# A change to a kernel

A Trainium2 kernel in Tile. Each change is traced through the code before it is run; then its result is given, and at the end why.

## The inputs

From the reference program:

~~~python
D_MODEL = 1024
BATCH = 1
SEQ = 1024
DEPTH = 2
N_MIXERS = 2
N_A_LAYERS = (DEPTH + 1) // 2
N_B_LAYERS = DEPTH // 2
RMS_EPS = 1e-6
LRU_WIDTH = D_MODEL
LRU_HEADS = 4
LRU_BLOCK = LRU_WIDTH // LRU_HEADS
CONV_WIDTH = 4
LRU_C = 8.0
RWKV_HEAD = 64
RWKV_HEADS = D_MODEL // RWKV_HEAD
DECAY_LORA = 64
AAA_LORA = 64
GATE_LORA = 128
RWKV_GN_EPS = 64e-5
MEM_LEN = 256
MEM_HEADS = 4
MEM_HEAD_DIM = D_MODEL // MEM_HEADS
D_FF = 4 * D_MODEL
kernel_name = "hybrid_rglru_rwkv7_memxattn"
~~~

The reference program's inputs, by name, type and shape:

~~~text
x: float32 [1, 1024, 1024]
mem: float32 [1, 256, 1024]
ln_gains: float32 [2, 6, 1024]
mem_norm: float32 [1024]
a_conv_w: float32 [1, 4, 1024]
a_conv_b: float32 [1, 1024]
a_w_in: float32 [1, 1024, 2048]
a_b_in: float32 [1, 2048]
a_gate_w: float32 [1, 2, 4, 256, 256]
a_gate_b: float32 [1, 2, 4, 256]
a_lambda: float32 [1, 1024]
a_w_out: float32 [1, 1024, 1024]
a_b_out: float32 [1, 1024]
b_mu: float32 [1, 6, 1024]
b_w_rkv: float32 [1, 3, 1024, 1024]
b_w0: float32 [1, 1024]
b_w1: float32 [1, 1024, 64]
b_w2: float32 [1, 64, 1024]
b_a0: float32 [1, 1024]
b_a1: float32 [1, 1024, 64]
b_a2: float32 [1, 64, 1024]
b_g1: float32 [1, 1024, 128]
b_g2: float32 [1, 128, 1024]
b_k_k: float32 [1, 1024]
b_k_a: float32 [1, 1024]
b_r_k: float32 [1, 16, 64]
b_gn_g: float32 [1, 1024]
b_gn_b: float32 [1, 1024]
b_w_o: float32 [1, 1024, 1024]
c_w_q: float32 [2, 1024, 1024]
c_w_kv: float32 [2, 1024, 2048]
c_w_o: float32 [2, 1024, 1024]
m_w_up: float32 [2, 1024, 4096]
m_w_down: float32 [2, 4096, 1024]
~~~

## The kernel

This version passes the check below. Parts that the changes do not touch are left out, as marked.

~~~python
from contextlib import ExitStack
import concourse.bass as bass
import concourse.tile as tile
from concourse import mybir
from concourse.masks import make_identity
F32 = mybir.dt.float32
F32R = mybir.dt.float32r
AF = mybir.ActivationFunctionType
ALU = mybir.AluOpType
AX = mybir.AxisListType
PSUM = bass.MemoryType.PSUM
DRAM = bass.MemoryType.DRAM
BUFS = {"u": 45}
LATE = 2
FETCH = (0, 2)
HALVES = 6
START = (1, 2, 2)
UP = (2, 2)
DOWN = (2, 2)
DSUMS = {"t1": ((0, 0), (0, 1), (0, 0)), "t2": ((0, 0), (1, 1), (0, 0)),
         "t3": ((0, 1), (1, 1), (0, 1)), "t4": ((1, 0), (1, 0), (0, 0))}
ROOM = {"w": 2}
D = 1024
KT = 8
EPS = 1e-6
class Nothing:
    def __getattr__(self, name):
        return self
    def __getitem__(self, key):
        return self
    def __call__(self, *a, **k):
        return self
    def __iter__(self):
        return iter([self, self])
class Net:
    def __init__(self, ctx, tc, I, plan=None):
        self.rec = plan is None
        self.plan = [] if self.rec else plan
        self.taken = self.loaded = self.split_done = 0
        self.raws, self.parts, self.rows = {}, {}, {}
        self.later, self.between = [], []
        self.depth, self.ahead = 2, 3
        self.I = I
        self.n = 0
        if self.rec:
            self.tc = self.nc = self.ctx = Nothing()
            ctx = tc = Nothing()
        else:
            self.tc, self.nc, self.ctx = tc, tc.nc, ctx
        self.cpool = ctx.enter_context(tc.tile_pool(name="cp", bufs=1))
        self.up = ctx.enter_context(tc.tile_pool(name="up", bufs=1))
        self.zp = ctx.enter_context(tc.tile_pool(name="zp", bufs=1))
        self.sp = ctx.enter_context(tc.tile_pool(name="sp", bufs=24))
        self.pstack = None
        self.psum_layout(4, 0)
        self.dp = ctx.enter_context(tc.tile_pool(name="dp", bufs=1, space=DRAM))
        nc = self.nc
        self.ident = self.const([128, 128], "ident")
        if not self.rec:
            make_identity(nc, self.ident)
        self.nhalf = self.const([128, 16], "nhalf")
        nc.gpsimd.memset(self.nhalf, -0.5)
        self.mem = [self.unit() for _ in range(2)]
        for i, t in enumerate(self.mem):
            nc.sync.dma_start(t, I["mem"][0, i * 128:i * 128 + 128, :])
        self.cols()
        self.cols_fill(nc.scalar, 128)
    def pin(self, ins):
        return self.tc.keep_in_program_order(ins)
    def nm(self, s):
        self.n += 1
        return f"{s}{self.n}"
    def const(self, shape, name):
        return self.cpool.tile(shape, F32, name=name, tag=name)
    def unit(self, dt=F32, tag="u"):
        return self.up.tile([128, 1024], dt, name=self.nm(tag), tag=tag, bufs=BUFS[tag])
    def half_big(self, shape, dt=F32):
        return self.zp.tile([128] + shape, dt, name=self.nm("z"), tag="z", bufs=2)
    def big(self, shape=(8, 512)):
        return [self.half_big(list(shape)) for _ in range(2)]
    def small(self, n=4):
        return self.sp.tile([128, 4], F32, name=self.nm("s"), tag="s")[:, :n]
    def psum_layout(self, two, one):
        if self.rec:
            self.pp = self.pq = Nothing()
            return
        if self.pstack is not None:
            self.pstack.close()
        self.pstack = self.ctx.enter_context(ExitStack())
        pool = lambda n, b: self.pstack.enter_context(self.tc.tile_pool(name=self.nm(n), bufs=b, space=PSUM))
        self.pp = pool("pp", two) if two else None
        self.pq = pool("pq", one) if one else None
    def psum(self):
        return self.pp.tile([128, 1024], F32, name=self.nm("p"), tag="p")
    def bank(self):
        return self.pq.tile([128, 512], F32, name=self.nm("q"), tag="q")
    def dram(self, shape, dt=F32):
        n = self.nm("d")
        return self.dp.tile(shape, dt, name=n, tag=n)
    def cols(self):
        nc, I = self.nc, self.I
        self.col_rows = rows = []
        self.coli = {}
        pos = 0
        self.colt = self.const([128, 328], "colt")
        def add(name, ap, n):
            nonlocal pos
            rows.append((ap.rearrange("a (k p) -> (a k) p", p=128), pos, n * 8))
            self.coli[name] = pos
            pos += n * 8
# ... lines 111 to 126 left out
    def cols_fill(self, queue, upto):
        nc = self.nc
        t = self.unit()
        start = self.col_rows[0][1]
        o = 0
        while self.col_rows and self.col_rows[0][1] + self.col_rows[0][2] <= upto:
            ap, pos, n = self.col_rows.pop(0)
            queue.dma_start(t[o:o + n, 0:128], ap)
            o += n
        p = self.part()
        nc.tensor.transpose(p[:, :o], t[:o, 0:128], self.ident[:o, :o])
        nc.vector.tensor_copy(self.colt[:, start:start + o], p[:, :o])
    def col(self, name, k):
        i = self.coli[name] + k
        return self.colt[:, i:i + 1]
    def colv(self, name, n=8):
        i = self.coli[name]
        return self.colt[:, i:i + n]
    def bcast(self, row):
        t = self.unit()
        self.nc.sync.dma_start(t, row.partition_broadcast(128))
        return t
    def split(self, src, h=None, l=None, view=None, eng=None):
        h = self.unit(F32R) if h is None else h
        l = self.unit(F32R) if l is None else l
        hv, lv = (h, l) if view is None else (view(h), view(l))
        self.nc.scalar.copy(hv, src)
        (eng or self.nc.vector).tensor_tensor(lv, src, hv, ALU.subtract)
        return h, l
    def load(self, desc):
# ... lines 157 to 193 left out
    def take(self, desc):
        if self.rec:
            self.plan.append(desc)
            return Nothing() if desc[0] in "dab" else (Nothing(), Nothing())
# ... lines 198 to 204 left out
        self.advance(i)
        return self.parts.pop(i)
    def within(self, i, j, room):
        return j < len(self.plan) and sum(ROOM.get(e[0], 1) for e in self.plan[i + 1:j + 1]) <= room
    def advance(self, i):
        while self.split_done < self.loaded and self.within(i, self.split_done, self.depth):
            j = self.split_done
            raw = self.raws.pop(j)
            kind = self.plan[j][0]
            if kind == "w":
# ... lines 215 to 224 left out
    def part(self):
        return self.bank() if self.pq is not None else self.psum()[:, 0:512]
    def halves(self):
        if self.pq is not None:
            return [self.bank() for _ in range(2)]
        p = self.psum()
        return [p[:, 0:512], p[:, 512:1024]]
    def wf(self, w, f):
        return self.take(("f", w[:, f * 128:f * 128 + 128]))
    def wk(self, rows):
        return self.take(("k", rows if isinstance(rows, list) else [rows]))
    def mm3(self, o, a, b, first, last, **kw):
        ah, al = a
        bh, bl = b
        mm = self.nc.tensor.matmul
        mm(o, ah, bh, start=first, stop=False, **kw)
        mm(o, ah, bl, start=False, stop=False, **kw)
        mm(o, al, bh, start=False, stop=last, **kw)
    def rstd(self, src, junk, n=D, eps=EPS, ss=None):
        nc = self.nc
        if ss is None:
            ss = self.small(1)
            nc.scalar.activation(junk, src, AF.Square, accum_out=ss)
        v = self.small(1)
        nc.gpsimd.tensor_scalar(v, ss, 1.0 / n, eps, ALU.mult, ALU.add)
        r = self.small(1)
        nc.gpsimd.tensor_tensor(r, v, self.nhalf[:, :1], ALU.pow)
        return r
    def prenorm_tile(self, x):
        o = self.unit()
        r = self.rstd(x, o)
        self.nc.vector.tensor_scalar(o, x, r, None, ALU.mult)
        return o
    def half(self, n=512, tiles=None):
        m = 1024 // n
        c = KT // m
        tiles = [self.unit(F32R) for _ in range(2 * c)] if tiles is None else tiles
        h, l = tiles[:c], tiles[c:]
        at = lambda t, k: t[k // m][:, (k % m) * n:(k % m) * n + n]
        return [(at(h, k), at(l, k)) for k in range(KT)]
    def transpose_in(self, xs, g, raw=None, dst=None):
# ... lines 266 to 268 left out
        for k in range(KT):
# ... lines 270 to 276 left out
            nc.scalar.activation(h, o, AF.Copy, scale=gc)
            if raw is not None:
                nc.scalar.activation(raw(k), o, AF.Copy, scale=gc)
            if raw is not None and k % 2:
                nc.gpsimd.tensor_tensor(l, raw(k), h, ALU.subtract)
            else:
                nc.vector.scalar_tensor_tensor(l, o, gc, h, ALU.mult, ALU.subtract)
        return dst
    def combine_in(self, xs, hf, g, B):
# ... lines 286 to 296 left out
        def parts(name, ts, big=False):
            if big:
                z = self.half_big([4, 1024], F32R)
                st = [z[:, i, :] for i in range(4)]
            else:
                st = [self.unit(F32R) for _ in range(4)]
            for i, t in enumerate(ts):
                self.split(t, st[i], st[2 + i])
            at = lambda o, k: st[o + k // 2][:, (k % 2) * 512:(k % 2) * 512 + 512]
            B[name] = [(at(0, k), at(2, k)) for k in range(4)]
        r = lambda h, j: [raw[h, 2 * j + i] for i in range(2)]
        if hf == 0:
            parts("b11", r(0, 0), True)
# ... lines 310 to 326 left out
    def combine_w(self, two, first):
# ... lines 328 to 330 left out
        s, t = self.unit(), self.unit()
        sub = lambda o, x, y: nc.gpsimd.tensor_tensor(o, x, y, ALU.subtract)
        nc.gpsimd.tensor_tensor(s[:, a], f1[:, a], f1[:, b], ALU.add)
        sub(s[:, b], s[:, a], f0[:, a])
# ... lines 335 to 344 left out
    def combine_d(self, name, g):
        f = self.rows[g]
        if name in DSUMS:
            o, x, y = DSUMS[name]
            for i in range(2):
                self.nc.gpsimd.tensor_tensor(f[o][i], f[x][i], f[y][i], ALU.subtract)
            return [self.split(f[o][0]), self.split(f[o][1], eng=self.nc.gpsimd)]
        return [self.split(t) for t in f[{"b11": (0, 0), "b21": (1, 0), "b22": (1, 1)}[name]]]
    def product(self, o, a, b, first, last):
        h, l = a
        for k in range(4):
            ks = slice(k * 128, k * 128 + 128)
            self.mm3(o, (h[:, ks], l[:, ks]), b[k], first and k == 0, last and k == 3, skip_group_check=True)
    def cphase(self, w, n, B, func, evac, ahead=2):
        nc = self.nc
        a, b = slice(0, 512), slice(512, 1024)
        st = {}
        def begin(i):
            two, first = self.take(("w", w, i))
            h, l = first
            x, z = self.part(), self.part()
            c0, c1 = self.unit(), self.unit()
            self.product(x, (h[:, a], l[:, a]), B["b11"], True, False)
            nc.scalar.copy(c0[:, a], x)
            self.product(z, (h[:, b], l[:, b]), B["b21"], True, True)
            nc.vector.tensor_add(c0[:, a], c0[:, a], z)
            st[i] = x, c0, c1, two, first
        def finish(i):
            x, c0, c1, two, first = st[i]
            st[i] = x, [], c0, c1, self.combine_w(two, first)
        def p6(x, y, c0, c1, A):
            self.product(x, A["s2"], B["t2"], False, False)
            nc.scalar.copy(c0[:, b], x)
        def p5(x, y, c0, c1, A):
            y.append(self.part())
            self.product(y[0], A["s1"], B["t1"], True, False)
            nc.scalar.copy(c1[:, b], y[0])
        def p7(x, y, c0, c1, A):
            self.product(x, A["s3"], B["t3"], False, False)
            nc.vector.tensor_add(c1[:, b], c1[:, b], x)
        def p3(x, y, c0, c1, A):
            self.product(y[0], A["s4"], B["b22"], False, True)
            nc.vector.tensor_add(c0[:, b], c0[:, b], y[0])
        def p4(x, y, c0, c1, A):
            self.product(x, A["a22"], B["t4"], False, True)
            nc.scalar.activation(c1[:, a], x, func)
        def end(i):
            c0, c1 = st.pop(i)[2:4]
            nc.scalar.activation(c0, c0, func)
            nc.scalar.activation(c1[:, b], c1[:, b], func)
            behind.append(evac(i, c0, c1))
        behind = []
        def rest():
            while behind:
                behind.pop(0)()
        def together(two, mid=lambda: None):
            for i in two:
                if i == n - 1:
                    self.depth, self.ahead = 0, 0
                begin(i)
                finish(i)
            mid()
            for step in (p5, p6, p7, p3, p4):
                for i in two:
                    step(*st[i])
            for i in two:
                end(i)
# ... lines 412 to 438 left out
    def tile_of(self, z):
        return lambda tt: z[tt // 4][:, :, (tt % 4) * 128:(tt % 4) * 128 + 128]
    def tphase(self, rows, z, post):
        zs = {}
        def zsplit(tt):
            if tt < 8:
                zs[tt] = self.split(z(tt), view=lambda t: t.rearrange("p (k t) -> p k t", t=128))
# ... lines 446 to 459 left out
    def catch_up(self):
        while self.later:
            self.later.pop(0)()
    def tail(self, grow, xsrc, xdst, nextg, raw=None, last=False, combine=False):
        nc = self.nc
        gb = self.bcast(grow)
# ... lines 466 to 468 left out
        def turn(xs, hf):
            if combine:
                return self.combine_in(xs, hf, nextg, xt)
            xt.append(self.transpose_in(xs, nextg, None if raw is None else (lambda k: raw[hf][:, k, :])))
        todo, held = {}, {}
        def fetch(tt):
            if tt < 8 and tt not in held:
                held[tt] = self.unit()
                nc.sync.dma_start(held[tt], xsrc[tt * 128:tt * 128 + 128, :])
# ... lines 478 to 498 left out
                def third():
                    nc.vector.tensor_scalar(o, x, rn, None, ALU.mult)
                    st["xs"].append(o)
                    if tt % 4 == 3:
                        self.later.append(lambda xs=st["xs"]: turn(xs, tt // 4))
                        st["xs"] = []
                todo[tt, 2] = third
            todo[tt, 1] = second
        def post(tt, src, ss=None):
            self.catch_up()
            first(tt, src, ss)
            for t, n in ((tt - 1, 1), (tt - 2, 2)) + (((tt, 1), (tt - 1, 2), (tt, 2)) if tt == 7 or mlp and tt == 3 else ()):
                if (t, n) in todo:
                    todo.pop((t, n))()
        return post, xt
    def head(self, x, g, raw=None, beside=(0, 0)):
        xt = []
        ts = [self.unit() for _ in range(8)]
        for i, t in enumerate(ts):
            self.nc.sync.dma_start(t, x[i * 128:i * 128 + 128, :])
        for hf in range(2):
            xs = [self.prenorm_tile(t) for t in ts[hf * 4:hf * 4 + 4]]
            self.memkv(0, beside[hf])
            xt.append(self.transpose_in(xs, g, None if raw is None else (lambda k: raw[hf][:, k, :])))
        return xt
    def lncol(self, layer, i):
        return self.coli["ln"] + (layer * 6 + i) * 8
# ... lines 526 to 540 left out
    def rglru(self, xt, post):
# ... lines 542 to 547 left out
        def u_head(hd):
            def evac(f, p):
                k = f - 8
                u = self.unit()
                nc.scalar.activation(u, p, AF.Identity, bias=self.col("b_in", f))
                c = self.unit()
                cw = lambda tap: self.col("conv_w", tap * 8 + k)
                nc.vector.tensor_scalar(c, u, cw(3), self.col("conv_b", k), ALU.mult, ALU.add)
                for s in (1, 2, 3):
                    nc.vector.scalar_tensor_tensor(c[:, s:], u[:, :1024 - s], cw(3 - s), c[:, s:], ALU.mult, ALU.add)
                conv[k] = (c, *self.split(c))
            self.fphase(w_in, [8 + 2 * hd, 9 + 2 * hd], xt, evac)
# ... lines 560 to 592 left out
        def y_tiles(fs):
            def evac(f, p):
                y = self.unit()
                nc.scalar.activation(y, p, AF.Gelu_apprx_tanh, bias=self.col("b_in", f))
                ys[f] = y
            self.fphase(w_in, fs, xt, evac)
        def mix(f):
            y, h = ys.pop(f), hs.pop(f)
            for hf in range(2):
                s = slice(hf * 512, hf * 512 + 512)
                nc.vector.tensor_mul(z[hf][:, f, :], y[:, s], h[:, s])
# ... lines 604 to 608 left out
        for f in range(4, 8):
            y_tiles([f])
            mix(f)
        bb = self.bcast(I["a_b_out"][0])
        def post_b(tt, p):
            t = self.unit()
            nc.vector.tensor_add(t, p, bb)
            post(tt, t)
        w = I["a_w_out"][0]
        self.tphase([w[k * 128:k * 128 + 128, :] for k in range(KT)], self.tile_of(z), post_b)
    def memory(self):
        nc, I = self.nc, self.I
        ts = self.mem
        self.mtd = self.dram([4, 128, 1024])
        self.kvd = [self.dram([8, 128, 512]) for _ in range(2)]
        self.kv_done = [0, 0]
        self.kv_store = None
        tiles = [self.unit(F32R) for _ in range(4)]
        self.mt = self.half(256, tiles)
        self.transpose_in([self.prenorm_tile(t) for t in ts], self.coli["mem_norm"], dst=self.mt)
        self.mt_tiles = tiles
    def memory_out(self):
        for i, t in enumerate(self.mt_tiles):
            self.pin(self.nc.sync.dma_start(self.mtd[i], t.bitcast(F32)))
    def memory_again(self):
        tiles = [self.unit(F32R) for _ in range(4)]
        for i, t in enumerate(tiles):
            self.nc.gpsimd.dma_start(t, self.mtd[i])
        self.mt = self.half(256, tiles)
    def memkv(self, layer, n):
        nc, w = self.nc, self.I["c_w_kv"][layer]
        for i in range(self.kv_done[layer], self.kv_done[layer] + n):
# ... lines 641 to 658 left out
            t = self.unit()
            nc.scalar.copy(t[:, 0:512], p)
            self.kv_flush()
            self.kv_store = self.kvd[layer][i], t
        self.kv_done[layer] += n
    def kv_flush(self):
        if self.kv_store is not None:
            d, t = self.kv_store
            self.pin(self.nc.sync.dma_start(d, t[:, 0:512]))
            self.kv_store = None
# ... lines 669 to 682 left out
    def xattn(self, layer, xt, post):
        nc, I = self.nc, self.I
        q = {}
        def evac(f, p):
            q[f] = self.split(p)
# ... lines 688 to 694 left out
        def scores(hd, hf):
# ... lines 696 to 708 left out
            e = self.unit()
            sm = self.small(4)
            for i in range(4):
                s = slice(i * 256, i * 256 + 256)
                nc.scalar.activation(e[:, s], p[:, s], AF.Exp, bias=mx[:, i:i + 1], scale=1.0 / 16.0, accum_out=sm[:, i:i + 1])
            nc.vector.reciprocal(sm, sm)
            for i in range(4):
                s = slice(i * 256, i * 256 + 256)
                nc.vector.tensor_scalar(e[:, s], e[:, s], sm[:, i:i + 1], None, ALU.mult)
            return e
        def flip(e):
            p = self.psum()
            for mt in range(2):
                for i in range(4):
                    nc.tensor.transpose(p[:, mt * 512 + i * 128:mt * 512 + i * 128 + 128],
                                        e[:, i * 256 + mt * 128:i * 256 + mt * 128 + 128], self.ident)
            return self.split(p)
        def values(hd, hf, pt):
            ph, pl = pt
            p = self.psum()
            for j in range(2):
                c = slice(hd * 256 + j * 128, hd * 256 + j * 128 + 128)
                for mt in range(2):
                    s = slice(mt * 512, mt * 512 + 512)
                    vh, vl = vt[mt]
                    self.mm3(p[:, j * 512:j * 512 + 512], (vh[:, c], vl[:, c]), (ph[:, s], pl[:, s]), mt == 0, mt == 1)
            nc.scalar.copy(z[hf][:, 2 * hd:2 * hd + 2, :], p.rearrange("p (j t) -> p j t", t=512))
        steps = [(hd, hf) for hd in range(4) for hf in range(2)]
        es, pts = {}, {}
        for i in range(len(steps) + 2):
            if i < len(steps):
                es[i] = scores(*steps[i])
            if 1 <= i <= len(steps):
                pts[i - 1] = flip(es.pop(i - 1))
            if i >= 2:
                values(*steps[i - 2], pts.pop(i - 2))
        w = I["c_w_o"][layer]
        self.tphase([w[k * 128:k * 128 + 128, :] for k in range(KT)], self.tile_of(z), post)
    def mlp(self, layer, xt, raw, post, late=None):
        nc, I = self.nc, self.I
        up, down = I["m_w_up"][layer], I["m_w_down"][layer]
        self.spill = spill = [self.dram([128, 7, 4, 512]) for _ in range(4)]
        half = lambda t: t.rearrange("p (e c) -> p e c", e=2)
        def out(i, c0, c1):
            to = spill[i // 4][:, :, i % 4, :]
# ... lines 754 to 757 left out
            def sums():
                r11, r21 = [half(c0)[:, e] for e in range(2)]
                r12, r22 = [half(c1)[:, e] for e in range(2)]
                st = [self.unit() for _ in range(2)]
                s1, s2, s3, s4 = [half(t)[:, e] for t in st for e in range(2)]
                tt = nc.gpsimd.tensor_tensor
                tt(s1, r21, r22, ALU.add)
                tt(s2, s1, r11, ALU.subtract)
                nc.gpsimd.dma_start(to[:, 3:5], half(st[0]))
                tt(s3, r11, r21, ALU.subtract)
                tt(s4, r12, s2, ALU.subtract)
                nc.gpsimd.dma_start(to[:, 5:7], half(st[1]))
# ... lines 770 to 776 left out
        left, right = slice(0, 512), slice(512, 1024)
        steps = (("p1", 0, "b11", "x", True, False, ((0, left, True),)),
                 ("p2", 1, "b21", "z", True, True, ((0, left, False),)),
                 ("p5", 3, "t1", "y", True, False, ((1, right, True),)),
# ... lines 781 to 784 left out
        W = lambda g: self.take(("d", down[g * 1024:g * 1024 + 1024, :], g))
        W(0)
        for g in range(4):
            if late and g >= LATE:
                late.pop(0)()
            ps = {}
            for n, (name, qa, qb, bank, begins, ends, to) in enumerate(steps):
                if n == 5 and g < 3:
                    W(g + 1)
                A = self.take(("a", g, qa))
                B = self.take(("b", qb, g))
                for p in range(4):
                    if begins:
                        ps[bank, p] = self.bank()
                    o = ps[bank, p]
                    for j in range(4):
                        at = slice((j % 2) * 512 + p * 128, (j % 2) * 512 + p * 128 + 128)
                        bt = slice((j % 2) * 512, (j % 2) * 512 + 512)
                        self.mm3(o, [t[:, at] for t in A[j // 2]], [t[:, bt] for t in B[j // 2]],
                                 begins and j == 0, ends and j == 3, skip_group_check=True)
                    for e, s, new in to:
                        to_ = acc[e][:, p, s]
                        if new and g == 0:
                            nc.scalar.copy(to_, o)
                        else:
                            nc.vector.tensor_add(to_, to_, o)
                    if g == 3 and name == "p3":
                        post(p, acc[0][:, p, :])
                    if g == 3 and name == "p7" and layer == 1 and p == 3:
                        sq = [self.small(1) for _ in range(2)]
                        nc.scalar.activation(self.unit()[:, right], acc[1][:, 3, right], AF.Square, accum_out=sq[0])
                    if g == 3 and name == "p4":
                        if layer == 1 and p == 3:
                            nc.scalar.activation(self.unit()[:, left], acc[1][:, 3, left], AF.Square, accum_out=sq[1])
                            nc.gpsimd.tensor_tensor(sq[0], sq[0], sq[1], ALU.add)
                            post(7, acc[1][:, 3, :], sq[0])
                        else:
                            post(4 + p, acc[1][:, p, :])
                if g == 0 and n == 1:
                    rest()
SO, ST, ML, ME = (2, 5, 7, 10), (6, 7, 8, 11), (10, 9, 11, 14), (12, 10, 13, 16)
DA = (2, 1)
LD = 6
POST = lambda nc: nc.vector
LC = 0.5 * 0.6065306597126334
def rwkv_consts(self):
    nc = self.nc
    c = self.const
    self.omu = c([128, 48], "omu")
    nc.vector.tensor_scalar(self.omu, self.colv("mu", 48), -1.0, 1.0, ALU.mult, ALU.add)
    self.w0h = c([128, 8], "w0h")
    nc.vector.tensor_scalar(self.w0h, self.colv("w0"), 0.5, None, ALU.mult)
    self.a0h = c([128, 8], "a0h")
    nc.vector.tensor_scalar(self.a0h, self.colv("a0"), 0.5, None, ALU.mult)
    self.kah = c([128, 8], "kah")
    nc.vector.tensor_scalar(self.kah, self.colv("k_a"), 0.5, None, ALU.mult)
    self.kam = c([128, 8], "kam")
    nc.vector.tensor_scalar(self.kam, self.colv("k_a"), -1.0, 1.0, ALU.mult, ALU.add)
    self.ind = c([128, 2], "ind")
    nc.gpsimd.memset(self.ind, 0.0)
    nc.gpsimd.memset(self.ind[0:64, 0:1], 1.0)
    nc.gpsimd.memset(self.ind[64:128, 1:2], 1.0)
    self.id64 = c([128, 64], "id64")
    nc.vector.tensor_add(self.id64, self.ident[:, 0:64], self.ident[:, 64:128])
    self.mask1 = c([128, 128], "mask1")
    nc.gpsimd.memset(self.mask1, 1.0)
    self.mask2 = c([128, 64], "mask2")
    nc.gpsimd.memset(self.mask2, 1.0)
    for h in range(2):
        r = slice(h * 64, h * 64 + 64)
        nc.gpsimd.affine_select(self.mask1[r, 0:64], self.mask1[r, 0:64], pattern=[[1, 64]], base=0,
                                channel_multiplier=-1, compare_op=ALU.is_ge, fill=0.0)
        nc.gpsimd.affine_select(self.mask2[r, :], self.mask2[r, :], pattern=[[1, 64]], base=-1,
                                channel_multiplier=-1, compare_op=ALU.is_ge, fill=0.0)
    self.db = c([128, 256], "db")
    self.pc = c([128, 128], "pc")
    self.ones = c([128, 128], "ones")
    nc.gpsimd.memset(self.ones, 0.0)
# ... lines 863 to 879 left out
def rwkv_lora_weights(self, parts):
# ... lines 881 to 885 left out
    for w, mu, n in parts:
# ... lines 887 to 889 left out
        for dst, m in ((now, self.omu[:, mu * 8:mu * 8 + 8]), (prev, self.colt[:, i:i + 8])):
            nc.vector.tensor_tensor(dst.rearrange("p (k c) -> p k c", c=128)[:, :, cs], rv[:, :, cs],
                                    m.unsqueeze(2).broadcast_to([128, 8, n]), ALU.mult)
        o += n
    return [self.split(t) for t in (prev, now)]
def rwkv_early(self):
    rwkv_consts(self)
    I = self.I
    return rwkv_lora_weights(self, [(I["b_w1"][0], 1, 64), (I["b_a1"][0], 4, 64)])
def rwkv_gate(self):
    return rwkv_lora_weights(self, [(self.I["b_g1"][0], 5, 128)])
def rwkv(self, X, xt, lw_wa, lw_g, post):
# ... lines 902 to 904 left out
    Vd = self.dram([1024, 2, 512])
    XTd = self.dram([128, 8, 1024])
    G1d, G2d = (self.dram([128, 8, 1024]) for _ in range(2))
    Pd = self.dram([1024, 1024])
# ... lines 909 to 913 left out
    self.psum_layout(2, 4)
    maps = [(lw_wa, self.unit(), self.unit()), (lw_g, self.unit(), self.unit())]
    raw = self.unit()
    nc.sync.dma_start(raw[0:64, :], I["b_w2"][0])
    nc.sync.dma_start(raw[64:128, :], I["b_a2"][0])
    wa2 = self.split(raw)
    xk = []
    for hf in range(2):
        o = hf * 512
        for lw, sh, hid in maps:
            ps = [self.bank() for _ in range(2)]
            for (wh, wl), p in zip(lw, ps):
                for k in range(KT):
                    ks = slice(k * 128, k * 128 + 128)
                    self.mm3(p, (wh[:, ks], wl[:, ks]), xt[hf][k], k == 0, k == KT - 1)
            nc.scalar.copy(sh[:, o:o + 512], ps[0])
            nc.vector.tensor_add(hid[:, o + 1:o + 512], ps[1][:, 1:], sh[:, o:o + 511])
            if hf:
                nc.vector.tensor_add(hid[:, 512:513], ps[1][:, 0:1], sh[:, 511:512])
            else:
                nc.vector.tensor_copy(hid[:, 0:1], ps[1][:, 0:1])
        if hf:
            h = maps[0][2]
            nc.scalar.activation(h[0:64, :], h[0:64, :], AF.Tanh)
            hwa = self.split(h)
        self.catch_up()
        xk.append(rwkv_make_mix(self, X, 2, hf))
    h = maps[1][2]
    nc.scalar.activation(h, h, AF.Tanh, scale=0.5)
    nc.vector.tensor_scalar(h, h, 0.5, 0.5, ALU.mult, ALU.add)
    nc.sync.dma_start(hgd, h)
    d01 = self.unit()
    nc.gpsimd.memset(d01, 1.0)
    nc.gpsimd.memset(d01[:, ::64], 0.0)
    ch = lambda t: t.rearrange("p (c t) -> p c t", t=64)
    hr = [slice(0, 64), slice(64, 128)]
    dk, st_k, mg, sol, ld, sm = {}, {}, {}, {}, {}, {}
    def decay(f):
        cs = slice(f * 128, f * 128 + 128)
        c1 = lambda t: t[:, f:f + 1]
        lw, a = self.unit(), self.unit()
        for t, r, b in ((lw, slice(0, 64), self.w0h), (a, slice(64, 128), self.a0h)):
            for hf in range(2):
                s = slice(hf * 512, hf * 512 + 512)
                p = self.bank()
                self.mm3(p, (wa2[0][r, cs], wa2[1][r, cs]), (hwa[0][r, s], hwa[1][r, s]), True, True)
                nc.scalar.activation(t[:, s], p, AF.Tanh, bias=c1(b), scale=0.5)
        nc.vector.tensor_scalar(lw, lw, -LC, -LC, ALU.mult, ALU.add)
        nc.vector.tensor_scalar(a, a, 0.5, 0.5, ALU.mult, ALU.add)
        IP = self.unit()
        nc.vector.tensor_tensor_scan(IP, d01, lw, 0.0, ALU.mult, ALU.add)
        P = lw
        nc.scalar.activation(P, IP, AF.Exp)
        nc.scalar.activation(IP, IP, AF.Exp, scale=-1.0)
        nc.sync.dma_start(Pd[cs, :], P)
        nc.gpsimd.tensor_copy(self.pc.rearrange("p (c q) -> p c q", q=8)[:, :, f], P[:, 63::64])
        dk[f] = a, P, IP
    def prep(f, pk):
        cs = slice(f * 128, f * 128 + 128)
        c1 = lambda t: t[:, f:f + 1]
        a, P, IP = dk.pop(f)
        kk = self.unit()
        nc.scalar.activation(kk, pk, AF.Copy, scale=self.col("k_k", f))
        kp = self.unit()
        nc.vector.tensor_scalar(kp, a, self.col("k_a", f), c1(self.kam), ALU.mult, ALU.add)
        nc.vector.tensor_mul(kp, kp, pk)
        sq = self.unit()
        nc.scalar.activation(sq, kk, AF.Square)
        nc.vector.tensor_mul(a, a, kk)
        at = kk
        nc.vector.scalar_tensor_tensor(ch(at)[:, :, 1:], ch(kk)[:, :, 1:], -1.0, ch(P)[:, :, :63], ALU.mult, ALU.mult)
        nc.vector.tensor_scalar(at[:, ::64], kk[:, ::64], -1.0, None, ALU.mult)
        nc.sync.dma_start(MVd[:, f, 0, :], at)
        nc.vector.tensor_mul(a, a, IP)
        nc.vector.tensor_mul(kp, kp, IP)
        for h in range(2):
            nc.sync.dma_start(STd[hr[h], f, h, :], a[hr[h], :])
            nc.sync.dma_start(STd[hr[h], f, 1 - h, :], kp[hr[h], :])
        st_k[f] = sq, a, at
    def sums(f):
        ps = sm[f] = self.bank()
        for tt in range(8):
            self.between.append(lambda tt=tt: mm(ps[:, tt * 2:tt * 2 + 2], st_k[f][0][:, tt * 128:tt * 128 + 128], self.ind,
                                                 start=True, stop=True))
    def gram(f):
        sq, a, at = st_k.pop(f)
        ps = sm.pop(f)
        d2 = self.sp.tile([128, 16], F32, name=self.nm("d2"), tag="d2", bufs=3)
        nc.vector.tensor_scalar(d2.rearrange("p (h t) -> p h t", h=2), ps[:, 0:16].rearrange("p (t h) -> p h t", h=2), 1e-24, None, ALU.max)
        nc.vector.reciprocal(d2, d2)
        for par in range(2):
            for h in range(2):
                nc.sync.dma_start(self.db[h * 64:h * 64 + 64, f * 16 + par * 8:f * 16 + par * 8 + 8],
                                  d2[par * 64:par * 64 + 64, h * 8:h * 8 + 8])
        mt = self.unit()
        dv = self.db[:, f * 16:f * 16 + 16].rearrange("p (a t) -> p t a", a=2)
        for e in range(2):
            pg = self.bank()
            for c in range(8):
                s = slice(c * 64, c * 64 + 64)
                sc = slice(e * 512 + c * 64, e * 512 + c * 64 + 64)
                for h in range(2):
                    rs = slice(h * 64, h * 64 + 64)
                    mm(pg[rs, s], a[rs, sc], at[rs, sc], start=True, stop=True)
            nc.vector.tensor_tensor(mt[:, e * 512:e * 512 + 512].rearrange("p (t a i) -> p t a i", a=2, i=64),
                                    pg.rearrange("p (t a i) -> p t a i", a=2, i=64),
                                    dv[:, e * 4:e * 4 + 4].unsqueeze(3).broadcast_to([128, 4, 2, 64]), ALU.mult)
        for h in range(2):
            for b in range(2):
                rs = slice(h * 64 + b * 32, h * 64 + b * 32 + 32)
                nc.sync.dma_start(Ld[f // 2, b, f % 2, h].rearrange("c s t -> s c t"), ch(mt)[rs, :, b * 32:b * 32 + 32])
            nc.sync.dma_start(Mod[f, h], ch(mt)[h * 64:h * 64 + 32, :, 32:64])
    def solve(q):
        L, xt_, tmp = (self.unit() for _ in range(3))
        nc.sync.dma_start(L, Ld[q].rearrange("b q h c s t -> (b q h c) (s t)"))
        Lv = L.rearrange("p (s t) -> p s t", t=32)
        nc.gpsimd.memset(xt_, 0.0)
        nc.gpsimd.memset(xt_[:, ::33], 1.0)
        xv_ = xt_.rearrange("p (j t) -> p j t", t=32)
        for s in range(31):
            n, m = s + 1, 31 - s
            tv = tmp[:, :n * m].rearrange("p (j t) -> p j t", t=m)
            nc.gpsimd.tensor_tensor(tv, xv_[:, 0:n, s:s + 1].broadcast_to([128, n, m]),
                                    Lv[:, s:s + 1, s + 1:].broadcast_to([128, n, m]), ALU.mult)
            nc.gpsimd.tensor_tensor(xv_[:, 0:n, s + 1:], xv_[:, 0:n, s + 1:], tv, ALU.add)
        nc.gpsimd.tensor_copy(tmp[0:64].rearrange("p (s j) -> p s j", j=32), xt_[0:64].rearrange("p (j s) -> p s j", s=32))
        sol[q] = xt_, tmp
    def solve_store(q):
        xt_, tmp = sol.pop(q)
        nc.sync.dma_start(Xd[q].rearrange("b q h c s t -> (b q h c) (s t)"), xt_)
        nc.sync.dma_start(Xnd[2 * q:2 * q + 2].rearrange("q h c s t -> (q h c) (s t)"), tmp[0:64])
    def merge_load(q):
        for f in (2 * q, 2 * q + 1):
            XT = self.unit()
            nc.gpsimd.memset(XT, 0.0)
            XN = self.unit()
            xc = ch(XT)
            for h in range(2):
                for b in range(2):
                    rs = slice(h * 64 + b * 32, h * 64 + b * 32 + 32)
                    nc.sync.dma_start(xc[rs, :, b * 32:b * 32 + 32], Xd[q, b, f % 2, h].rearrange("c s t -> s c t"))
                nc.sync.dma_start(XN[h * 64:h * 64 + 32, 0:512].rearrange("p (c t) -> p c t", t=32), Xnd[f, h].rearrange("c s t -> s c t"))
                nc.sync.dma_start(XN[h * 64:h * 64 + 32, 512:1024].rearrange("p (c t) -> p c t", t=32), Mod[f, h])
            mg[f] = XN, XT
    def merge(q):
        for f in (2 * q, 2 * q + 1):
            XN, XT = mg.pop(f)
            xc = ch(XT)
            r0 = [slice(h * 64, h * 64 + 32) for h in range(2)]
            r1 = [slice(h * 64 + 32, h * 64 + 64) for h in range(2)]
            ps = self.bank()
            for c in range(16):
                s = slice(c * 32, c * 32 + 32)
                for h in range(2):
                    mm(ps[r1[h], s], XN[r0[h], 512 + c * 32:544 + c * 32], XN[r0[h], s], start=True, stop=True, tile_position=(h * 64, h * 64 + 32))
            for h in range(2):
                nc.scalar.copy(XN[r1[h], 512:1024], ps[r1[h], :])
            ps = self.bank()
            for c in range(16):
                s = slice(c * 32, c * 32 + 32)
                for h in range(2):
                    mm(ps[r0[h], s], XN[r1[h], 512 + c * 32:544 + c * 32], xc[r1[h], c, 32:64],
                       start=True, stop=True, tile_position=(h * 64 + 32, h * 64))
            for h in range(2):
                nc.scalar.copy(xc[r0[h], :, 32:64], ps[r0[h], :].rearrange("p (c t) -> p c t", t=32))
            nc.sync.dma_start(XTd[:, f, :], XT)
    def aside(step):
        for fn, steps in ((solve_store, ST), (merge, ME), (merge_load, ML), (solve, SO)):
            if step in steps:
                fn(steps.index(step))
    self.depth, self.ahead = DA
    xr, xv = [], []
    for f in range(8):
        decay(f)
        if f == 7:
            self.later.append(lambda: xr.append(rwkv_make_mix(self, X, 0, 0)))
        if f:
            sums(f - 1)
        self.fphase(I["b_w_rkv"][0, 1], [f], xk, prep)
        if f:
            gram(f - 1)
        aside(f)
    xr.append(rwkv_make_mix(self, X, 0, 1))
    def early(f):
        ld[f] = self.unit()
        nc.sync.dma_start(ld[f], Pd[f * 128:f * 128 + 128, :])
    def evac_r(f, p):
        r = ld.pop(f)
        nc.vector.tensor_mul(r, r, p)
        nc.sync.dma_start(MVd[:, f, 1, :], r)
    turns = [[f] for f in range(6)] + [[6, 7]]
    for fs in turns:
        for f in fs:
            early(f)
        if len(fs) > 1:
            self.later.append(lambda: xv.append(rwkv_make_mix(self, X, 3, 0)))
        if fs[0] == 0:
            sums(7)
        self.fphase(I["b_w_rkv"][0, 0], fs, xr, evac_r)
        if fs[0] == 0:
            gram(7)
        aside(8 + fs[0])
    xv.append(rwkv_make_mix(self, X, 3, 1))
    lowr = self.half_big([4, 1024], F32R)
    raw = self.unit()
    nc.sync.dma_start(raw, hgd)
# ... lines 1120 to 1124 left out
    def evac_v(f, p):
        cs = slice(f * 128, f * 128 + 128)
        vt = self.unit()
        nc.scalar.copy(vt, p)
        pr, kp = ld.pop(f)
        nc.vector.scalar_tensor_tensor(pr, pr, self.col("r_k", f), kp, ALU.mult, ALU.mult)
        if f % 2 == 0:
            vk[:] = [self.unit() for _ in range(2)]
        for e in range(2):
            pt = self.bank()
            for i in range(4):
                tt = e * 4 + i
                nc.tensor.transpose(pt[:, i * 128:i * 128 + 128], vt[:, tt * 128:tt * 128 + 128], self.ident)
            nc.scalar.copy(vk[e].rearrange("p (t h g i) -> p t h g i", h=2, g=2, i=64)[:, :, :, f % 2, :],
                           pt.rearrange("p (t h i) -> p t h i", h=2, i=64))
            if f % 2:
# ... lines 1141 to 1156 left out
    def early(f):
        cs = slice(f * 128, f * 128 + 128)
        ld[f] = [self.unit() for _ in range(2)]
        nc.sync.dma_start(ld[f][0], MVd[:, f, 1, :])
        for h in range(2):
            nc.sync.dma_start(ld[f][1][hr[h], :], STd[hr[h], f, 1 - h, :])
    svv = lambda t: t.rearrange("p (h q i) -> p q h i", q=8, h=2)
    heads = [(q, h) for q in range(4) for h in range(2)]
    cst, prs, z, mvb = {}, {}, [], []
    def load(n):
# ... lines 1167 to 1185 left out
        xu = self.unit().rearrange("p (q t) -> p q t", t=128)
        nc.sync.dma_start(xu, XTd[:, :, ts])
        pcs = self.unit().rearrange("p (e q t) -> p e q t", e=2, q=8)
        for e in range(2):
            c, cs = 2 * n + e, slice(e * 64, e * 64 + 64)
            cst[c] = dict(st=[t[:, e] for t in sts], mv=mv[:, :, :, :, cs], xt=xu[:, :, cs],
                          pcs=pcs[:, e], pcc=self.pc[:, c * 8:c * 8 + 8].unsqueeze(2), gts=[])
    def load_late(n):
        if n >= 8:
# ... lines 1195 to 1207 left out
    def scan_scale(c):
        if c >= 15:
            return
        s = cst[c]
        s["sc"] = self.unit()
        scv = s["sc"].rearrange("p (q w t) -> p q w t", q=8, w=2)
        for g in range(2):
            qs = slice(4 * g, 4 * g + 4)
            nc.gpsimd.tensor_tensor(scv[:, qs], s["st"][g], s["pcc"][:, qs].unsqueeze(3).broadcast_to([128, 4, 2, 64]), ALU.mult)
    def scan_gram(c, groups):
        if c >= 16:
            return
        s = cst[c]
        for g in groups:
# ... lines 1222 to 1227 left out
            for h in range(2):
                o = hr[1 - h]
                nc.vector.tensor_tensor(gt[o, :, h, 0:64], pv[o, :, h, 0:64],
                                        self.mask2[o].unsqueeze(1).broadcast_to([64, 2, 64]), ALU.mult)
                nc.scalar.copy(gt[hr[h], :, h, 0:64], s["mv"][hr[h], 2 * g:2 * g + 2, h, 0, :])
            nc.vector.tensor_tensor(gt[:, :, :, 64:128], pv[:, :, :, 64:128],
                                    self.mask1[:, 0:64].unsqueeze(1).unsqueeze(1).broadcast_to([128, 2, 2, 64]), ALU.mult)
            if c < 15:
                if g % 2 == 0:
                    s["tp"] = self.bank().rearrange("p (q h i) -> p q h i", q=4, h=2)
                tp = s["tp"][:, 2 * (g % 2):2 * (g % 2) + 2]
                for pp in range(2):
                    q = 2 * g + pp
                    nc.tensor.transpose(tp[:, pp].rearrange("p h i -> p (h i)"), s["sc"][:, q * 128:q * 128 + 128], self.ident)
                nc.scalar.copy(gt[:, :, :, 128:192], tp)
            s["gts"].append(gt)
    yq = lambda t: t.rearrange("p (q i) -> p q i", i=64)
    over = lambda t: t.unsqueeze(2).broadcast_to([128, 8, 64])
    def post_mean(c):
        s = cst[c]
        s["n"] = mean, var = [self.sp.tile([128, 8], F32, name=self.nm("g8"), tag="g8", bufs=8) for _ in range(2)]
        nc.vector.tensor_reduce(mean, yq(s["y"][:, 0:512]), op=ALU.add, axis=AX.X)
        nc.gpsimd.tensor_scalar(mean, mean, -1.0 / 64, 0.0, ALU.mult, ALU.add)
    def post_var(c):
        s = cst[c]
        y = s["y"]
        mean, var = s["n"]
        nc.vector.tensor_tensor(yq(y[:, 0:512]), yq(y[:, 0:512]), over(mean), ALU.add)
        self.pin(nc.scalar.activation(y[:, 512:1024], y[:, 0:512], AF.Square))
        nc.vector.tensor_reduce(var, yq(y[:, 512:1024]), op=ALU.add, axis=AX.X)
        nc.gpsimd.tensor_scalar(var, var, 1.0 / 64, 64e-5, ALU.mult, ALU.add)
        nc.gpsimd.tensor_tensor(var, var, self.nhalf[:, :8], ALU.pow)
    def post_norm(c):
        s = cst[c]
        y = s["y"]
        mean, var = s["n"]
        POST(nc).tensor_tensor(yq(y[:, 0:512]), yq(y[:, 0:512]), over(var), ALU.mult)
    def flip_out(c):
        s = cst.pop(c)
        y, (g1, g2) = s["y"], s["gs"]
        p = self.part()
        for q in range(4):
            nc.tensor.transpose(p[:, q * 128:q * 128 + 128], y[:, q * 128:q * 128 + 128], self.ident)
        if c % 2 == 0:
            z.append(self.unit().rearrange("p (k t) -> p k t", t=128))
        t = slice((c % 2) * 64, (c % 2) * 64 + 64)
        o = z[-1][:, :, t]
        nc.vector.tensor_mul(o, p.rearrange("p (k t) -> p k t", t=64), g1[:, :, t])
        nc.gpsimd.tensor_add(o, o, g2[:, :, t])
# ... lines 1277 to 1291 left out
    for c in range(16):
# ... lines 1293 to 1297 left out
        dbv = self.db[:, 0:128].rearrange("p (q a t) -> p q a t", a=2, t=8)[:, :, c % 2, c // 2:c // 2 + 1]
        gt_of = lambda q: gts[q // 2][:, q % 2]
        W, U, S, wsb = [], [], [], []
        y = self.unit()
        yp = self.bank()
        Y = yp.rearrange("p (q i) -> p q i", i=64)
        for m in range(2):
# ... lines 1305 to 1309 left out
            w_ = y[:, 512 + m * 256:768 + m * 256].rearrange("p (q i) -> p q i", i=64)
            nc.scalar.copy(w_, W[m])
            wsb.append(w_)
            for q, h in heads:
                mm(Y[hr[h], m * 4 + q, :], mv[:, m * 4 + q, h, 1, :], sv[:, m * 4 + q, h, :],
                   start=(m == 0 and q == 0), stop=False)
            if c < 15:
                for h in range(2):
                    nc.gpsimd.tensor_tensor(pcs[hr[h], m * 4:m * 4 + 4, :], sv[hr[h], m * 4:m * 4 + 4, h, :],
                                            pcc[hr[h], m * 4:m * 4 + 4].broadcast_to([64, 4, 64]), ALU.mult)
        scan_scale(c + 1)
        scan_gram(c + 1, (0, 1))
# ... lines 1322 to 1325 left out
        for m in range(2):
# ... lines 1327 to 1329 left out
            for h in range(2):
                nc.vector.tensor_tensor(sv[hr[h], qs, h, :], U[m][hr[h]], dbv[hr[h], qs].broadcast_to([64, 4, 64]), ALU.mult)
        scan_gram(c + 1, (2,))
        if c < 15:
# ... lines 1334 to 1342 left out
        for m in range(2):
            for q, h in heads:
                mm(Y[hr[h], m * 4 + q, :], gt_of(m * 4 + q)[:, h, 64:128], sv[:, m * 4 + q, h, :], start=False,
                   stop=(m == 1 and q == 3))
        nc.scalar.copy(y[:, 0:512], yp)
        s["y"] = y
        post_mean(c)
    post_var(15)
    post_norm(15)
    self.psum_layout(4, 0)
    self.later += [lambda: flip_out(14), lambda: flip_out(15)]
    w = I["b_w_o"][0]
    rows = []
    for q in range(4):
        for h in range(2):
            rows.append([w[(2 * q + pp) * 128 + h * 64:(2 * q + pp) * 128 + h * 64 + 64, :] for pp in range(2)])
    self.tphase(rows, lambda tt: z[tt], post)
def network(net, I, out):
    x = [I["x"][0]] + [net.dram([1024, 1024]) for _ in range(5)] + [out[0]]
    early = []
    g = lambda l, i: I["ln_gains"][l, i]
    net.memory()
    net.memkv(0, START[0])
# ... lines 1366 to 1372 left out
    for l in range(2):
# ... lines 1374 to 1382 left out
        else:
            post, nxt = net.tail(g(1, 5), x[5], x[6], None, last=True)
        net.mlp(l, xt, raw, post, [lambda: early.append(rwkv_early(net)), lambda: early.append(rwkv_gate(net))] if l == 0 else None)
def kernel(**inputs):
    import numpy as np
    import concourse.bacc as bacc
    from concourse.bass_utils import run_bass_kernel_spmd
    nc = bacc.Bacc("TRN2", target_bir_lowering=False, num_devices=1, dynamic_dma_scratch_size=2048)
    arrays, I = {}, {}
    for name in inputs:
        a = np.ascontiguousarray(inputs[name])
        arrays["in_" + name] = a
        I[name] = nc.dram_tensor("in_" + name, a.shape, mybir.dt.from_np(a.dtype), kind="ExternalInput").ap()
    out = nc.dram_tensor("out", (1, 1024, 1024), F32, kind="ExternalOutput").ap()
# ... lines 1397 to 1404 left out
~~~

## The check

Each version is built for the chip and then run in the instruction-level simulator with its race detector on. The run must end, and the outputs must be finite and agree with the reference within bounds. A version can fail by a data race, a semaphore race, a deadlock, NaN or inf, wrong values, a read of memory that it has not written, or a refusal by the build. The simulator fills memory that was never written with NaN and refuses most reads of bytes that still belong to an earlier tile. Tile gives a tile its slot at its first write; tiles of one tag take their slots in the order in which the code first writes them, while other ready work may be reordered; a deadlock over slots is found when the kernel is built.

## Change 1, to the kernel above

~~~diff
--- before.py
+++ after.py
@@ -1,4 +1,4 @@
-from contextlib import ExitStack
+from contextlib import ExitStack, contextmanager
 import concourse.bass as bass
 import concourse.tile as tile
 from concourse import mybir
@@ -67,6 +67,14 @@
         self.cols_fill(nc.scalar, 128)
     def pin(self, ins):
         return self.tc.keep_in_program_order(ins)
+    @contextmanager
+    def behind(self):
+        with ExitStack() as stack:
+            if not self.rec:
+                last = {i.engine: i for i in self.nc.cur_bb.bb.instructions}
+                for i in last.values():
+                    stack.enter_context(self.tc.issue_after(i))
+            yield
     def nm(self, s):
         self.n += 1
         return f"{s}{self.n}"
@@ -822,7 +830,9 @@
                             post(4 + p, acc[1][:, p, :])
                 if g == 0 and n == 1:
                     rest()
-SO, ST, ML, ME = (2, 5, 7, 10), (6, 7, 8, 11), (10, 9, 11, 14), (12, 10, 13, 16)
+SL, SO, ST = (6, 7, 9, 11), (7, 8, 10, 12), (12, 10, 12, 14)
+ML, ME, MS = (13, 11, 13, 15), (14, 12, 14, 16), (15, 13, 15, 17)
+SE = [lambda nc: nc.gpsimd] + [lambda nc: nc.vector] * 3
 DA = (2, 1)
 LD = 6
 POST = lambda nc: nc.vector
@@ -947,7 +957,7 @@
     nc.gpsimd.memset(d01[:, ::64], 0.0)
     ch = lambda t: t.rearrange("p (c t) -> p c t", t=64)
     hr = [slice(0, 64), slice(64, 128)]
-    dk, st_k, mg, sol, ld, sm = {}, {}, {}, {}, {}, {}
+    dk, st_k, mg, sol, ld, sm, xts = {}, {}, {}, {}, {}, {}, {}
     def decay(f):
         cs = slice(f * 128, f * 128 + 128)
         c1 = lambda t: t[:, f:f + 1]
@@ -966,7 +976,7 @@
         nc.scalar.activation(P, IP, AF.Exp)
         nc.scalar.activation(IP, IP, AF.Exp, scale=-1.0)
         nc.sync.dma_start(Pd[cs, :], P)
-        nc.gpsimd.tensor_copy(self.pc.rearrange("p (c q) -> p c q", q=8)[:, :, f], P[:, 63::64])
+        nc.scalar.copy(self.pc.rearrange("p (c q) -> p c q", q=8)[:, :, f], P[:, 63::64])
         dk[f] = a, P, IP
     def prep(f, pk):
         cs = slice(f * 128, f * 128 + 128)
@@ -979,13 +989,13 @@
         nc.vector.tensor_mul(kp, kp, pk)
         sq = self.unit()
         nc.scalar.activation(sq, kk, AF.Square)
-        nc.vector.tensor_mul(a, a, kk)
+        nc.gpsimd.tensor_tensor(a, a, kk, ALU.mult)
         at = kk
         nc.vector.scalar_tensor_tensor(ch(at)[:, :, 1:], ch(kk)[:, :, 1:], -1.0, ch(P)[:, :, :63], ALU.mult, ALU.mult)
         nc.vector.tensor_scalar(at[:, ::64], kk[:, ::64], -1.0, None, ALU.mult)
         nc.sync.dma_start(MVd[:, f, 0, :], at)
-        nc.vector.tensor_mul(a, a, IP)
-        nc.vector.tensor_mul(kp, kp, IP)
+        nc.gpsimd.tensor_tensor(a, a, IP, ALU.mult)
+        nc.gpsimd.tensor_tensor(kp, kp, IP, ALU.mult)
         for h in range(2):
             nc.sync.dma_start(STd[hr[h], f, h, :], a[hr[h], :])
             nc.sync.dma_start(STd[hr[h], f, 1 - h, :], kp[hr[h], :])
@@ -1023,23 +1033,26 @@
                 rs = slice(h * 64 + b * 32, h * 64 + b * 32 + 32)
                 nc.sync.dma_start(Ld[f // 2, b, f % 2, h].rearrange("c s t -> s c t"), ch(mt)[rs, :, b * 32:b * 32 + 32])
             nc.sync.dma_start(Mod[f, h], ch(mt)[h * 64:h * 64 + 32, :, 32:64])
-    def solve(q):
-        L, xt_, tmp = (self.unit() for _ in range(3))
+    def solve_load(q):
+        sol[q] = [self.unit() for _ in range(3)]
+        L, xt_, tmp = sol[q]
         nc.sync.dma_start(L, Ld[q].rearrange("b q h c s t -> (b q h c) (s t)"))
-        Lv = L.rearrange("p (s t) -> p s t", t=32)
         nc.gpsimd.memset(xt_, 0.0)
         nc.gpsimd.memset(xt_[:, ::33], 1.0)
+    def solve(q):
+        L, xt_, tmp = sol[q]
+        eng = SE[q](nc)
+        Lv = L.rearrange("p (s t) -> p s t", t=32)
         xv_ = xt_.rearrange("p (j t) -> p j t", t=32)
         for s in range(31):
             n, m = s + 1, 31 - s
             tv = tmp[:, :n * m].rearrange("p (j t) -> p j t", t=m)
-            nc.gpsimd.tensor_tensor(tv, xv_[:, 0:n, s:s + 1].broadcast_to([128, n, m]),
-                                    Lv[:, s:s + 1, s + 1:].broadcast_to([128, n, m]), ALU.mult)
-            nc.gpsimd.tensor_tensor(xv_[:, 0:n, s + 1:], xv_[:, 0:n, s + 1:], tv, ALU.add)
-        nc.gpsimd.tensor_copy(tmp[0:64].rearrange("p (s j) -> p s j", j=32), xt_[0:64].rearrange("p (j s) -> p s j", s=32))
-        sol[q] = xt_, tmp
+            eng.tensor_tensor(tv, xv_[:, 0:n, s:s + 1].broadcast_to([128, n, m]),
+                              Lv[:, s:s + 1, s + 1:].broadcast_to([128, n, m]), ALU.mult)
+            eng.tensor_tensor(xv_[:, 0:n, s + 1:], xv_[:, 0:n, s + 1:], tv, ALU.add)
+        eng.tensor_copy(tmp[0:64].rearrange("p (s j) -> p s j", j=32), xt_[0:64].rearrange("p (j s) -> p s j", s=32))
     def solve_store(q):
-        xt_, tmp = sol.pop(q)
+        L, xt_, tmp = sol.pop(q)
         nc.sync.dma_start(Xd[q].rearrange("b q h c s t -> (b q h c) (s t)"), xt_)
         nc.sync.dma_start(Xnd[2 * q:2 * q + 2].rearrange("q h c s t -> (q h c) (s t)"), tmp[0:64])
     def merge_load(q):
@@ -1076,11 +1089,16 @@
                        start=True, stop=True, tile_position=(h * 64 + 32, h * 64))
             for h in range(2):
                 nc.scalar.copy(xc[r0[h], :, 32:64], ps[r0[h], :].rearrange("p (c t) -> p c t", t=32))
-            nc.sync.dma_start(XTd[:, f, :], XT)
+            xts[f] = XT
+    def merge_store(q):
+        for f in (2 * q, 2 * q + 1):
+            nc.sync.dma_start(XTd[:, f, :], xts.pop(f))
     def aside(step):
-        for fn, steps in ((solve_store, ST), (merge, ME), (merge_load, ML), (solve, SO)):
-            if step in steps:
-                fn(steps.index(step))
+        for fn, steps in ((merge_store, MS), (merge, ME), (merge_load, ML), (solve_store, ST), (solve, SO), (solve_load, SL)):
+            for q in range(4):
+                if steps[q] == step:
+                    with self.behind():
+                        fn(q)
     self.depth, self.ahead = DA
     xr, xv = [], []
     for f in range(8):
~~~

### Trace

1. The diff, in order.
   - Import of `contextmanager`.
   - New method `behind`: one `issue_after` per engine.
   - Step tables: `SL, SO, ST`, `ML, ME, MS` and `SE`.
   - New dict `xts`.
   - `decay`: the write of `self.pc` moves from GpSimd to ScalarE.
   - `prep`: three SBUF multiplies on `a` and `kp` move from VectorE to GpSimd.
   - `solve` splits into `solve_load` (L, memsets of `xt_`) and `solve` on `SE[q]`, all tag "u".
   - `solve_store` unpacks three tiles.
   - `merge` keeps `XT` in `xts`; `merge_store` writes `XTd`.
   - `aside` loops over q, in a new function order.
   - No PSUM tag, constant or explicit semaphore is added.

2. `behind`. `last = {i.engine: i for i in self.nc.cur_bb.bb.instructions}` keeps the last traced instruction of each engine, and each one opens `issue_after`. Could these edges form a cycle? Each edge runs from an instruction traced inside the block to one traced before it on the same engine. Data edges also run backwards in trace order, so the two kinds together stay acyclic. Slots are a separate matter, taken in step 9. In the recording pass `if not self.rec` skips the body. The local list `behind = []` in `cphase` is a different name from the attribute `self.behind`.

3. `decay`. `nc.scalar.copy(self.pc.rearrange(...)[:, :, f], P[:, 63::64])` takes 16 fp32 elements per partition, SBUF to SBUF, which is legal on ScalarE. P comes from a ScalarE `activation` just before. The Trainium skill (VectorE) warns that the `DRAIN` after each op does not make a same-engine read after write safe, so here the order rests on a wait; `P` and `self.pc` are tracked tiles, so Tile supplies it. The bytes written per f are unchanged: columns f, f+8, ..., f+120. The readers `pcc` and `scan_scale` come much later through the same tile.

4. `prep`. `nc.gpsimd.tensor_tensor(a, a, kk, ALU.mult)` is followed by a VectorE instruction that overwrites `at = kk`. Could the overwrite pass the GpSimd read? Both name the tile `kk`, which gives a write-after-read dependency across engines. Next, `a*IP` and `kp*IP` read `IP`, which ScalarE wrote, and the two `STd` stores follow on the same tiles. The one multiply with a PSUM operand, `nc.vector.tensor_mul(kp, kp, pk)`, stays on VectorE, so the Trainium skill's rule (PSUM) that GpSimd cannot reach PSUM is kept. `gram` reads `a` and `at` as matmul operands and is ordered by the same tiles.

5. `solve_load` and `solve`. `solve_load` writes L by DMA, then `xt_` with zeros and the diagonal `::33` with ones. `tmp` gets only a name; its first write is the multiply at s=0.
   - s=0: n=1, m=31, so 31 elements of `tmp` are written and the same 31 are read.
   - s=15: n=16, m=16, 256 elements.
   - s=30: n=31, m=1, 31 elements.
   - Final copy: `tmp[0:64]` receives all 1024 columns before `solve_store` sends `tmp[0:64]`.

   Each `tv` is read exactly where it was just written, so no unwritten byte is read. The add is in place with identical input and output patterns; the other input is `tmp`, so there is no shifted overlap.

6. Is `solve` legal on VectorE for q=1..3? Both inputs lie in SBUF and start at partition 0, so the hang that the Trainium skill (VectorE) describes for inputs starting in different quadrants cannot arise. The patterns are 3-D with zero-step broadcasts and fp32. The final `tensor_copy` goes from `xt_` to `tmp`, two different tiles, so 2-port mode meets no overlap. The GpSimd memset before a VectorE solve is ordered through `xt_`.

7. The tables per q, in the order load, solve, store, merge load, merge, merge store.
   - q=0: 6, 7, 12, 13, 14, 15.
   - q=1: 7, 8, 10, 11, 12, 13.
   - q=2: 9, 10, 12, 13, 14, 15.
   - q=3: 11, 12, 14, 15, 16, 17.

   All rise strictly, so the function order inside one step cannot run a stage of one q before its source. Sources of `Ld`: `gram(1)` runs in trip f=2, `gram(3)` in f=4, `gram(5)` in f=6, and `gram(7)` in the r turn of fs[0]=0, before `aside(8)`. L loads at 6, 7, 9 and 11, always after its gram. Steps 12, 13, 14 and 15 hold repeated entries; `for q in range(4): if steps[q] == step` serves both, which `index` would not have done.

8. Are steps 15 to 17 reached? Printed calls are `aside(f)` for 0..7 and `aside(8 + fs[0])` for 8..14. The old `ME` holds 16, so the working kernel must call `aside` beyond 14 in an unprinted line, or `XTd[:, 6:8]` would stay unwritten. Whether 15 and 17 are also called, and where `load(0)` stands relative to 17, is not printed. The old tables used neither number. This stays open and is not counted as a finding.

9. Slots of tag "u", 45 in all. Between steps 13 and 14 the new parts hold `XN` and `XT` for q=0 and q=2, 8 tiles, plus `xt_` and `tmp` of q=3, 10 in total. `xts` of q=1 was stored at 13. Before the change, q=0 and q=2 were merge-loaded together between 11 and 12, 8 tiles; between 13 and 14 nothing was held. The turn [6, 7] also holds two `ld` tiles and receives `xv` from `rwkv_make_mix`, whose tile count is not printed, nor is that of `take`. In the older trip f=7, three solve tiles coexisted with `st_k[6]` (3) and `dk[7]` (3) while `xr` was being made: 9 tiles, against 12 now (10 plus two `ld`). The growth over that old point is about three slots. The total cannot be formed, so no overflow is shown.

   `merge` needs no new "u" tile; it writes banks and `XN`/`XT`. Its PE edge points backwards, so a deadlock over these slots arises only if the program-order live count itself exceeds 45.

10. `merge` and `merge_store`. `xts[f] = XT` for both f, then one step later `nc.sync.dma_start(XTd[:, f, :], xts.pop(f))`. The DMA reads `XT` after the ScalarE copies into `xc[r0[h], :, 32:64]`; the tile carries that dependency. `XTd` is a Tile DRAM tile, so the `xu` loads traced after the stores are ordered behind them. `sol.pop(q)` yields three values in `solve_store`, matching the list.

11. PSUM. `merge` takes two banks per f at steps 12, 14, 14 and 16; each bank is evacuated by `nc.scalar.copy` right after its matmuls. At step 14 two merges run in sequence, using eight bank tiles one after another over four slots. In that step `sums(7)` has long been consumed by `gram(7)`, so no open bank is held across.

12. Weighing. Operands are legal on their new engines, every new read has an earlier writer on a tracked tile, the stage order is right for all four q, and the new issue edges run backwards in trace order. Two things remain possible rather than shown: slot pressure on "u" around step 14, which would end in a deadlock at build, and the unprinted calls for 15 and 17. The riskiest new access is the late `XTd` store at 17 against the `xu` load, closed by the DRAM tile's dependency provided the store is traced first. The forecast is that the version passes.

Verdict before the run: it passes the check (chance of passing: 72 in 100).

### Result

The version passed the check.

## Why change 1 passed

A near version produced NaN or inf:

~~~text
NonfiniteError: d1590_9998 has 32768 nan elements, 25%
~~~

From that version to this one:

~~~diff
--- before.py
+++ after.py
@@ -1096,7 +1096,8 @@
     def aside(step):
         for fn, steps in ((merge_store, MS), (merge, ME), (merge_load, ML), (solve_store, ST), (solve, SO), (solve_load, SL)):
-            if step in steps:
-                with self.behind():
-                    fn(steps.index(step))
+            for q in range(4):
+                if steps[q] == step:
+                    with self.behind():
+                        fn(q)
     self.depth, self.ahead = DA
     xr, xv = [], []
~~~

The easiest place to break was `aside`. The new tables repeat steps: `ST` has 12 twice, `ML` 13 twice, `ME` 14 twice and `MS` 15 twice, each time for q=0 and q=2. The near version ran `fn(steps.index(step))`, and `index` gives only the first position. So `solve_store(2)`, `merge_load(2)`, `merge(2)` and `merge_store(2)` were never called, and `XTd[:, f, :]` for f=4 and f=5 was never written.

The message fits. One `xu` load, `nc.sync.dma_start(xu, XTd[:, :, ts])`, covers 128 × 8 × 128 = 131072 elements. Two missing f of eight are 128 × 2 × 128 = 32768, which is 25%. The message names no variable, so `d1590_9998` is likely `XTd`, read by such a load.

In this version `for q in range(4):` with `if steps[q] == step:` runs every q whose entry matches. Each q also rises strictly through load, solve, store, merge load, merge and merge store. The kernel before the change could use `index` because no step repeated inside any of its tables.

The deciding rule comes from the code: `index` returns the first match. The check adds that unwritten memory holds NaN.

On a chip. No chip run of this version is shown, and a pass in the simulator leaves that open.

The trace in hindsight. The forecast was right. Step 7 decided it: it listed the repeated entries and saw that the loop serves both where `index` would not.

Step 9 is false in "three solve tiles coexisted with st_k[6] (3) and dk[7] (3)". In the old trip f=7 only `xt_` and `tmp` of q=1 were held; `solve(2)` ran in `aside(7)`, after `st_k[6]` and `dk[7]` were popped. That makes 8 tiles, not 9, so the growth to 12 is four, not "about three slots".

Steps 8 and 9 rested on left-out lines. The pass settles both doubts for this build: steps 15 to 17 are called in time for `XTd`, and the tag "u" slots do not deadlock.

To carry over. When a step table gains repeated entries, check that its dispatcher calls every matching entry rather than the first match that `index` returns, and that each index still passes through all its stages in order.
